# A change to a kernel

A Trainium2 kernel in raw Bass. Each change is traced through the code before it is run; then its result is given, and at the end why.

## The inputs

From the reference program:

~~~python
D_MODEL = 1024
BATCH = 1
SEQ = 512
DEPTH = 2
GRID_W = 64
CTX_LEN = 256
EPS = 1e-6
RET_HEADS = 8
RET_DV = D_MODEL // RET_HEADS
RET_DK = RET_DV // 2
RET_CHUNK = 128
ROPE_BASE = 10000.0
CONF_WIDTH = D_MODEL // 2
CONF_TAPS = 31
HY_WIDTH = D_MODEL // 2
HY_ORDER = 2
HY_SHORT_TAPS = 3
HY_BANDS = 16
HY_EMB = 2 * HY_BANDS + 1
HY_HIDDEN = 64
HY_DECAY_SHORT_PCT = 0.3
HY_DECAY_LONG_PCT = 1.5
HY_DECAY_TARGET = 1e-2
PEER_HEADS = 8
PEER_NKEYS = 128
PEER_EXPERTS = PEER_NKEYS * PEER_NKEYS
PEER_DKEY = D_MODEL // PEER_HEADS
PEER_TOPK = 16
PEER_TOKEN_BLOCK = 128
N_BRANCH = 3
OFF_Q = 0
OFF_K = OFF_Q + RET_HEADS * RET_DK
OFF_V = OFF_K + RET_HEADS * RET_DK
OFF_G = OFF_V + RET_HEADS * RET_DV
OFF_CONF = OFF_G + RET_HEADS * RET_DV
OFF_HY = OFF_CONF + 2 * CONF_WIDTH
OFF_GATE = OFF_HY + (HY_ORDER + 1) * HY_WIDTH
IN_COLS = OFF_GATE + N_BRANCH * D_MODEL
kernel_name = "hybrid_retention_conformer_hyena_peer_dit"
~~~

The reference program's inputs, by name, type and shape:

~~~text
x: float32 [1, 512, 1024]
c: float32 [1, 1024]
ctx: float32 [1, 256, 1024]
c_ctx: float32 [1024]
ada_w: float32 [2, 1024, 6144]
ada_b: float32 [2, 6144]
norm1_g: float32 [2, 1024]
norm2_g: float32 [2, 1024]
w_in: float32 [2, 1024, 8704]
ret_decay_logit: float32 [2, 2, 8]
ret_gn_g: float32 [2, 1024]
w_br_ret: float32 [2, 1024, 1024]
conf_dw_w: float32 [2, 31, 512]
conf_dw_b: float32 [2, 512]
conf_ln_g: float32 [2, 512]
conf_ln_b: float32 [2, 512]
w_br_conf: float32 [2, 512, 1024]
hy_short_w: float32 [2, 3, 1536]
hy_short_b: float32 [2, 1536]
hy_w1: float32 [2, 33, 64]
hy_b1: float32 [2, 64]
hy_freq: float32 [2, 64]
hy_w2: float32 [2, 64, 64]
hy_b2: float32 [2, 64]
hy_w3: float32 [2, 64, 2048]
hy_b3: float32 [2, 2048]
hy_bias: float32 [2, 2, 512]
w_br_hy: float32 [2, 512, 1024]
w_out: float32 [2, 1024, 1024]
peer_wq: float32 [2, 1024, 1024]
peer_keys: float32 [2, 8, 2, 128, 64]
peer_u: float32 [2, 16384, 1024]
peer_v: float32 [2, 16384, 1024]
final_g: float32 [1024]
~~~

## The kernel

This version passes the check below. Parts that the changes do not touch are left out, as marked.

~~~python
import math
from contextlib import ExitStack
import numpy as np
import concourse.bass as bass
from concourse import mybir
F32 = mybir.dt.float32
U32 = mybir.dt.uint32
F32R = mybir.dt.float32r
BF16 = mybir.dt.bfloat16
ALU = mybir.AluOpType
ACT = mybir.ActivationFunctionType
AX = mybir.AxisListType
ds = bass.ds
P = 128
# ... lines 15 to 25 left out
NK = 128
TOPK = 16
NMIX, NQ = 92, 8
LOW = -3.0e38
# ... lines 30 to 38 left out
        self.sem = stack.enter_context(nc.semaphore(name))
        self.base = 0
    def at(self, n):
        return n + self.base
    def add(self, n):
        self.base += n
def build(nc, xT, cT, ctxT, final_g, ada, mix, peer_u, peer_uv, peer_rows, peer_v, par, hw1, hw2, hw3, keys, k_mats, k_rope,
          k_dec, k_decc, k_feat_x, k_feat_c, k_win_x, k_win_c, k_dft_x, k_dft_c, out):
    stack = ExitStack()
    with stack:
        M0 = -(-(14208 + NPAR + 267) // 8) * 8
# ... lines 50 to 52 left out
        ps = stack.enter_context(nc.psum_tensor("psum", [P, 8, 512], F32))
# ... lines 54 to 56 left out
        ctx_ids_d = nc.dram_tensor("ctx_ids_scratch", (2, P, P), U32, kind="Internal").ap()
        ctx_gates_d = nc.dram_tensor("ctx_gates_scratch", (2, P, P), F32, kind="Internal").ap()
        def new(name):
            return Count(nc, stack, name)
        loaded = [new(f"weights_loaded_{k}") for k in range(4)]
        blocks_done = new("blocks_done")
        bank_free = new("bank_free")
# ... lines 64 to 66 left out
        pe_a, pe_b = new("pe_first"), new("pe_second")
# ... lines 68 to 74 left out
        score_ready, prob_ready, value_done = new("scores_ready"), new("probabilities_ready"), new("values_weighed")
        var_ready, squared, gated = new("variance_ready"), new("squares_ready"), new("heads_gated")
        rs_ready, spread_ready, normed = new("inverse_roots_ready"), new("inverse_roots_spread"), new("heads_normed")
        u_hi, v_hi = new("u_rounded"), new("v_rounded")
        u_split, v_split = new("u_split"), new("v_split")
        block_hi, block_lo = new("block_rounded"), new("block_split")
        w_gated, w_rounded, w_ready = new("w_gated"), new("w_rounded"), new("w_split")
        rows_out, columns_done = new("ada_rows_out"), new("ada_columns_done")
        root_ready = new("root_ready")
        gates_in = [new("gates_loaded_0"), new("gates_loaded_1")]
        rows_in = [new(f"expert_rows_loaded_{k}") for k in range(6)]
        gate_stored = [new("gate_half_stored_0"), new("gate_half_stored_1")]
# ... lines 87 to 92 stand in the diff
        ctx_rows_in = [new(f"ctx_rows_loaded_{k}") for k in range(6)]
        short_begun = new("short_filter_begun")
        merged_ready, merged_rounded, merged_split = new("merged_chunks_ready"), new("merged_chunks_rounded"), new("merged_chunks_split")
        chunk_rounded, u_chunk_split = new("u_chunks_rounded"), new("u_chunks_split")
        rope_in = new("rotation_tables_loaded")
        lag_in = new("lags_loaded")
        keys_in = new("keys_loaded")
        spectrum_read = new("spectrum_read")
        hyena_out, odd_out = new("hyena_channels_out"), new("odd_half_out")
        a_ready, a_free, o_done = new("hidden_ready"), new("hidden_read"), new("outputs_done")
        def flat(at, n):
            return kept[:, at:at + n] if at < M0 else arena[:, at - M0:at - M0 + n]
        def area(at, *shape):
            n = int(np.prod(shape))
            v = flat(at, n)
            if len(shape) == 2:
                v = v.rearrange("p (a b) -> p a b", b=shape[1])
            if len(shape) == 3:
                v = v.rearrange("p (a b c) -> p a b c", b=shape[1], c=shape[2])
            return v
# ... lines 113 to 175 left out
        def streamed(n, products):
            place[0] += n
            blocks_done.add(n)
            bank_free.add(products)
            for k in range(4):
                loaded[k].add(16 * n // 4)
        def pe_linear(pe, first, n, act, T):
            with pe.Fori(0, n // 4) as i:
                for k in range(4):
                    pe.wait_ge(loaded[k].sem, loaded[k].at(16 * i + (4 * first + 16)))
                    pe.wait_ge(bank_free.sem, bank_free.at(4 * i + (first + k + 1)))
# ... lines 187 to 200 left out
        def act_round(act, x, hi):
            for kc in range(x.shape[1]):
                act.activation(hi[:, kc, :], x[:, kc, :], ACT.Copy).then_inc(act_a.sem, 1)
# ... lines 204 to 208 left out
        def act_round_block(act, hi2, j, n, k):
            act.wait_ge(loaded[k % 4].sem, loaded[k % 4].at(4 * j + (16 * (k // 4) + 16)))
            act.wait_ge(blocks_done.sem, blocks_done.at(j + (k - 1)))
            act.activation(hi2[:, k % 2, :], ring[:, k % 4, :], ACT.Copy).then_inc(block_hi.sem, 1)
# ... lines 213 to 228 left out
        def skewed_after_norm(n, prepare, finish):
            for j in range(n):
                if 2 < j + 1 < n:
                    prepare(4 * ((j + 1) // 4), (j + 1) % 4)
                finish(j // 4, j % 4)
        def pe_split_block(pe, hi2, first, n0, j, k, x, T):
            pe.wait_ge(block_lo.sem, block_lo.at(j + (n0 + k + 1)))
            pe.wait_ge(bank_free.sem, bank_free.at(j + (first + k + 1)))
            for kc in range(KC):
                c = slice(kc * P, (kc + 1) * P)
                last = pe_products(pe, ps[:, k, 0:T], (hi2[:, k % 2, c], ring_lo[:, k, c]),
                                   (x[0][:, kc, :], x[1][:, kc, :]), kc == 0, kc == KC - 1)
            last.then_inc(blocks_done.sem, 1)
        def pe_split_linear(pe, hi2, first, n0, n, x, T):
            with pe.Fori(0, n // 4) as i:
                for k in range(4):
                    pe_split_block(pe, hi2, first, n0, 4 * i, k, x, T)
        def pe_linear_after_norm(pe, hi2, n, x, T):
            for j in range(2, n):
                pe_split_block(pe, hi2, 0, 0, 4 * (j // 4), j % 4, x, T)
        ctx_weight = area(M0 + 38312, P)
        ctx_id = area(M0 + 38160, P).bitcast(U32)
# ... lines 251 to 359 left out
        def act_ada(act, h):
            act.wait_ge(blocks_done.sem, blocks_done.at(2 * h + 2))
            act.activation(ada_rows[:, h % 2, :], ps[:, ADA_ROW, 256 * (h % 2):256 * (h % 2) + 256], ACT.Copy).then_inc(rows_out.sem, 1)
# ... lines 363 to 409 left out
        with nc.Block() as block:
# ... lines 411 to 426 left out
            def _(dve):
                dve.memset(eps, EPS)
                dve.memset(lt[:, 0, :], 0.0).then_inc(bank_free.sem, 4)
# ... lines 430 to 739 left out
        def stage_norm(s, norm, dst, rs):
            T = T_OF[s]
            with nc.Block() as block:
                @block.scalar
                def _(act):
                    for kc in range(KC):
                        act.activation(dst[:, kc, :], res[s][:, kc, :], ACT.Square).then_inc(act_a.sem, 1)
                    act.wait_ge(pe_a.sem, pe_a.at(1))
                    act.activation(rs, ps[:, 7, 0:T], ACT.Sqrt, bias=eps).then_inc(root_ready.sem, 1)
                    for kc in range(KC):
# ... lines 750 to 754 left out
                        else:
                            act.activation(dst[:, kc, :], dst[:, kc, :], ACT.Copy, scale=fin_g[:, kc:kc + 1])
                @block.tensor
                def _(pe):
# ... lines 759 to 761 left out
                    last.then_inc(pe_a.sem, 1)
# ... lines 763 to 771 left out
            pe_a.add(1)
            dve_a.add(KC)
        def stage_norm_split(s, norm, dst, rs, x, split, after_filters=False, beside=None):
            T = T_OF[s]
            hi, lo, hi2 = split
            with nc.Block() as block:
# ... lines 778 to 792 left out
                def _(act):
                    for kc in range(KC):
                        act.activation(dst[:, kc, :], res[s][:, kc, :], ACT.Square).then_inc(chunk_summed.sem, 1)
                    for k in range(2):
                        act_round_block(act, hi2, 0, 0, k)
                    act.wait_ge(pe_a.sem, pe_a.at(1))
# ... lines 799 to 808 left out
                    act_round_block(act, hi2, 0, 0, 2)
                @block.tensor
                def _(pe):
# ... lines 812 to 824 left out
                    last.then_inc(pe_a.sem, 1)
# ... lines 826 to 864 left out
            pe_a.add(1)
# ... lines 866 to 895 left out
        both = {s: places(s) for s in ("C", "X")}
# ... lines 897 to 900 left out
        def stage_project(s, m, full, beside=None):
            T, nt = m["T"], m["nt"]
            n_qk = 8 if full else 4
            total = 44 if full else 12
# ... lines 905 to 913 left out
            with nc.Block() as block:
                @block.sync
                def _(sp):
                    if beside == "dots":
                        sp.dma_start(ctx_rows_d[0], ctx_turned).then_inc(store_done.sem, 16)
                    load_ahead(sp, total)
                if beside:
                    assert sum(deal) + NORM_ROWS[beside] == P and sum(deal[32:]) == LATE_ROWS[beside]
                    @block.gpsimd
                    def _(pool):
                        late = P - LATE_ROWS[beside]
                        gather_ctx(pool, beside, FIRST_ROWS + 6, late)
                        pool.wait_ge(bank_free.sem, bank_free.at(32 + 4))
                        gather_ctx(pool, beside, late, P)
                @block.tensor
                def _(pe):
                    pe_linear_after_norm(pe, hi2, n_qk, (u_hi, u_lo), T)
                    with pe.Fori(0, 2) as i:
                        for k in range(4):
                            pe.wait_ge(loaded[k].sem, loaded[k].at(16 * i + (4 * n_qk + 16)))
                            pe.wait_ge(bank_free.sem, bank_free.at(4 * i + (n_qk + k + 1)))
# ... lines 935 to 942 left out
                def _(act):
                    def rounder(first, n0):
                        return lambda j, k: act_round_block(act, hi2, j + first, n0, k)
                    def sigmoid(first):
                        def finish(i, k):
                            act.wait_ge(blocks_done.sem, blocks_done.at(4 * i + (first + k + 1)))
                            act.wait_ge(bank_free.sem, bank_free.at(4 * i + (first + k + 1)))
# ... lines 950 to 953 left out
                    if beside:
                        for k in range(3, 8):
                            act_round_block(act, hi2, 0, 0, k)
                        if beside == "dots":
                            act.wait_ge(store_done.sem, store_done.at(16))
                        for k in range(2):
                            act.wait_ge(loaded[k].sem, loaded[k].at(16 * 4 + 16))
                            act.activation(hi2[:, k, :], ring[:, k, :], ACT.Copy).then_inc(block_hi.sem, 1)
                        gates = sigmoid(16)
                        for k in range(28):
                            if k < 8 or k < 16 and k % 2:
                                gates(k // 4, k % 4)
                            if k + 2 < 28:
                                act_round_block(act, hi2, 16, 8, k + 2)
                        return
                    skewed_after_norm(n_qk, rounder(0, 0), nothing)
# ... lines 970 to 975 left out
                def _(dve):
                    def rest(n0):
                        return lambda j, k: dve_rest_block(dve, hi2, j + n0, k)
                    def keep_qk(i, k):
                        dve.wait_ge(blocks_done.sem, blocks_done.at(4 * i + (k + 1)))
                        dve.tensor_copy(qk[:, ds(4 * T * i + (off + k) * T, T)], ps[:, k, 0:T]).then_inc(bank_free.sem, 1)
                    def keep_v(i, k):
# ... lines 983 to 986 left out
                        dve.scalar_tensor_tensor(v[:, :, ds(4 * P * i + k * P, P)], head_sum[:, k % 2].unsqueeze(2).broadcast_to([P, nt, P]),
                                                 -1.0 / DV, x, ALU.mult, ALU.add).then_inc(bank_free.sem, 1)
                    def keep_g(i, k):
                        dve.wait_ge(gate_ready.sem, gate_ready.at(4 * i + (k + 1)))
                        dve.tensor_tensor(g[:, ds(4 * T * i + k * T, T)], ps[:, k, 0:T], tmp[:, k, :], ALU.mult)\
                           .then_inc(bank_free.sem, 1)
                    cp_flat = m["cp"].rearrange("p a b -> p (a b)")
                    cstep = T + 2 * HALF
                    def keep_glu(i, k):
                        if k % 2:
                            dve.wait_ge(gate_ready.sem, gate_ready.at(2 * i + (8 + (k + 1) // 2)))
                            dve.tensor_tensor(cp_flat[:, ds(2 * cstep * i + (k // 2) * cstep + HALF, T)],
                                              ps[:, k - 1, 0:T], tmp[:, k, :], ALU.mult).then_inc(bank_free.sem, 2)
                    hp_flat = m["hp"].rearrange("p a b -> p (a b)")
                    hstep = T + 2
                    def keep_hp(i, k):
                        dve.wait_ge(blocks_done.sem, blocks_done.at(4 * i + (32 + k + 1)))
                        dve.tensor_copy(hp_flat[:, ds(4 * hstep * i + k * hstep + 1, T)], ps[:, k, 0:T]).then_inc(bank_free.sem, 1)
# ... lines 1005 to 1040 left out
                    else:
                        skewed_after_norm(n_qk, rest(0), keep_qk)
# ... lines 1043 to 1062 left out
            block_hi.add(total - 8)
            block_lo.add(total - 8)
            streamed(total, total)
        def stage_retention(s, m):
# ... lines 1067 to 1101 left out
            with nc.Block() as block:
# ... lines 1103 to 1110 left out
                def _(act):
                    def backward(c, h):
# ... lines 1113 to 1115 left out
                        act.activation(tables[c % 2][h], lag, ACT.Copy, scale=back_rate[:, head:head + 1])\
# ... lines 1117 to 1345 left out
        def stage_conformer(s, m):
# ... lines 1347 to 1359 left out
            with nc.Block() as block:
# ... lines 1361 to 1365 left out
                def _(pe):
                    def merge_block(i, k):
                        pe.wait_ge(loaded[k].sem, loaded[k].at(16 * i + 16))
                        pe.wait_ge(bank_free.sem, bank_free.at(4 * i + (k + 1)))
# ... lines 1370 to 1374 left out
                    def mean_of(bank, x):
                        for c in range(CT4):
                            last = pe.matmul(ps[:, bank, 0:T], mean_c, x[:, c, :], start=c == 0, stop=c == CT4 - 1)
                        last.then_inc(pe_a.sem, 1)
# ... lines 1379 to 1391 left out
                def _(act):
                    def gate(i, k):
                        act.wait_ge(blocks_done.sem, blocks_done.at(4 * i + (k + 1)))
                        act.wait_ge(bank_free.sem, bank_free.at(4 * i + (k + 1)))
# ... lines 1396 to 1406 left out
                    act.wait_ge(pe_a.sem, pe_a.at(2))
# ... lines 1408 to 1412 left out
                def _(dve):
                    def merge(i, k):
                        dve.wait_ge(blocks_done.sem, blocks_done.at(4 * i + (k + 1)))
                        dve.wait_ge(gate_ready.sem, gate_ready.at(2 * i + (k + 1) // 2))
                        dve.tensor_tensor(mg[:, ds(2 * T * i + (k // 2) * T, T)], ps[:, k, 0:T], tmp[:, k - 1, :], ALU.mult)\
                           .then_inc(bank_free.sem, 2)
# ... lines 1419 to 1438 left out
                    dve.wait_ge(pe_a.sem, pe_a.at(1))
# ... lines 1440 to 1455 left out
            pe_a.add(2)
# ... lines 1457 to 1462 left out
        def stage_hyena(s, m):
# ... lines 1464 to 1480 left out
            with nc.Block() as block:
                @block.scalar
                def _(act):
                    def keep(u):
                        act.wait_ge(pe_a.sem, pe_a.at(u + 1))
                        for b in range(ne):
                            last = act.activation(ztm[:, 2 * b:2 * b + 2, half(u)], ps[:, b, :].rearrange("p (n c) -> p n c", c=256), ACT.Copy)
                        last.then_inc(act_a.sem, 1)
                    def keep_odd(u):
                        for k in range(ne):
# ... lines 1491 to 1494 left out
                            act.activation(odd_s[:, f % 2], ps[:, 5 + 2 * (f % 2), :].rearrange("p (r c) -> p r c", r=2), ACT.Copy)                               .then_inc(odd_out.sem, 1)
# ... lines 1496 to 1512 left out
                def _(pe):
                    def turn(u):
# ... lines 1515 to 1523 left out
                        last.then_inc(pe_a.sem, 1)
# ... lines 1525 to 1619 left out
            pe_a.add(4)
# ... lines 1621 to 1628 left out
        def stage_merge_out(s, m):
# ... lines 1630 to 1638 left out
            with nc.Block() as block:
# ... lines 1640 to 1643 left out
                def _(pe):
                    def merge_block(i, n):
# ... lines 1646 to 1658 left out
                        if kind < 2:
                            pe.wait_ge(bank_free.sem, bank_free.at(12 * i + (3 * c + 1)))
# ... lines 1661 to 1674 left out
                    pe.wait_ge(bank_free.sem, bank_free.at(4 + 21))
# ... lines 1676 to 1683 left out
                    for k in range(2, 8):
                        pe_split_block(pe, hi2, OUT, OUT, 4 * (k // 4), k % 4, (mo_hi, mo_lo), T)
                @block.scalar
                def _(act):
# ... lines 1688 to 1693 left out
                    def round_merged(c):
                        act.wait_ge(merged_ready.sem, merged_ready.at(c + 1))
                        act.activation(mo_hi[:, c, :], m["merged"][:, c, :], ACT.Copy).then_inc(merged_rounded.sem, 1)
                    act_round_block(act, hi2, 0, 0, 0)
                    for kc in range(KC):
                        act.activation(u_hi[:, kc, :], m["u"][:, kc, :], ACT.Copy).then_inc(chunk_rounded.sem, 1)
                    act_round_block(act, hi2, 0, 0, 1)
                    act_round(act, m["hc"], hc_hi)
                    act_round(act, z, z_hi)
                    for i in range(2):
                        for n in range(12):
                            if 12 * i + n > 0:
                                act_round_block(act, hi2, 12 * i, 0, n + 1)
# ... lines 1707 to 1709 left out
                    act_round_block(act, hi2, OUT, 0, 1)
                    round_merged(7)
                    for k in range(2, 8):
                        act_round_block(act, hi2, OUT, 0, k)
                @block.vector
                def _(dve):
                    def merge(i, c):
# ... lines 1717 to 1720 left out
                        last.then_inc(bank_free.sem, 3)
# ... lines 1722 to 1730 left out
                    def add_out(k):
                        dve.wait_ge(blocks_done.sem, blocks_done.at(OUT + k + 1))
                        x = res_flat[s][:, T * k:T * k + T]
                        dve.scalar_tensor_tensor(x, ps[:, k % 4, 0:T], mod[:, 16 + k, SEG[s]:SEG[s] + 1], x, ALU.mult, ALU.add)\
                           .then_inc(bank_free.sem, 1)
# ... lines 1736 to 1753 left out
                        add_out(k)
                        if k + 2 < 8:
                            dve_rest_block(dve, hi2, OUT, k + 2)
            gate_ready.add(16)
            for c in (merged_ready, merged_rounded, merged_split, chunk_rounded, u_chunk_split):
                c.add(KC)
            act_a.add(8)
            dve_a.add(2)
            block_hi.add(OUT + 8)
            block_lo.add(OUT + 8)
            streamed(OUT + 8, OUT + 8)
# ... lines 1765 to 1770 stand in the diff
                    sp.dma_start(keys_sb.rearrange("p a b -> p (a b)"), keys[l]).then_inc(keys_in.sem, 16)
# ... lines 1772 to 1787 stand in the diff
            streamed(8, 8)
        def mixer(l, s):
            m = both[s]
            beside = None if s == "C" else "dots" if l < DEPTH - 1 else "adds"
            stage_norm_split(s, 0, m["u"], area(M0 + 8192, T_OF[s]), area(M0 + 8704, KC, T_OF[s]), m["project_split"],
                             s == "C" or l > 0, beside)
            stage_project(s, m, True, beside)
            if beside == "adds":
                stage_merge_ctx()
                stage_norm_split("C", 0, late_ctx["u"], area(late_ctx["rest"], CTX), area(M0 + 18552, KC, CTX),
                                 late_ctx["project_split"])
                stage_project("C", late_ctx, False)
            stage_retention(s, m)
            stage_conformer(s, m)
            stage_hyena(s, m)
            stage_merge_out(s, m)
        TOK = SEQ + CTX
        ht = {"X": area(M0, KC, SEQ), "C": area(M0 + 4096, KC, CTX)}
        gate_half = [area(M0 + 12288 + 8192 * h, NK, 64) for h in range(2)]
# ... lines 1807 to 1812 stand in the diff
        TD_OF = [TD if l != HALVED else TD - P // 2 for l in range(DEPTH)]
        row_id = [area(7808 + 128 * g, P).bitcast(U32) for g in range(2)]
        gate_in = area(M0 + 38144, P)
        ctx_ids = [area(M0 + 19576, P).bitcast(U32), ctx_id]
        ctx_gates = [area(M0 + 19704 + 128 * t, P) for t in range(2)]
        ctx_turned = area(M0 + 18552, D)
        row_ids = area(7808, P // 2, 3).bitcast(U32)
        half_ids, half_gates = area(M0 + 38160, P).bitcast(U32), area(M0 + 38312, P)
        half_ids_in, half_gates_in = area(8000, P // 2).bitcast(U32), area(8064, P // 2)
        fold = area(8128, P // 2)
        def slot_gate(l):
            return area(M0 + 37888, P // 2, 3) if l == HALVED else area(M0 + 37888, P, 2)
        def stage_select(l, s, with_ada):
            T = T_OF[s]
            dense = DENSE if s == "X" else 0
# ... lines 1828 to 1836 stand in the diff
            half_f = area(small + 2304, 2, 8, TOPK)
            picked = area(small + 2560, 3, 128)
            row_f = area(small + 2944, 128)
            total = area(small + 3328, 8)
            picked_t = area(small, 3, 128)
            weight = picked_t[:, 2, :]
            a = M0 + 6144
            PAIRS = 7 * TOPK
            by_row = area(a + 4096, 8, PAIRS).rearrange("p h (r c) -> p h r c", c=TOPK)
            swapped, shift = area(small + 384, 128), area(small + 2944, 128)
            sc, sc2, cand = area(a, 8, 2, NK), area(a + 2048, 8, 2, NK), area(a + 4096, 8, PAIRS)
            cand2 = area(a, 8, PAIRS)
            hot = [area(at, 2, 4, NK) for at in (M0 + 4096, M0 + 5120, a + 5120)]
            hot_i, hot_j = ([x[:, n] for x in hot] for n in range(2))
            q3 = qp[:, 0:8 * T].rearrange("p (h t) -> p h t", t=T)
            iota16 = iota[:, 0:TOPK].unsqueeze(1).unsqueeze(1).broadcast_to([P, 16, TOPK, TOPK])
# ... lines 1853 to 1862 left out
            with nc.Block() as block:
# ... lines 1864 to 1870 left out
                            sp.dma_start(ring[:, k % 4, :], source).then_inc(loaded[k % 4].sem, 16)
                    for n in range(nt):
                        if with_ada:
                            load(n, 0, 7)
                        if halved and n == dense:
                            sp.wait_ge(half_picked.sem, half_picked.at(1))
                            for to, x in ((half_ids_in, half_ids), (half_gates_in, half_gates)):
                                for r in range(2):
                                    sp.dma_start(to[64 * r:64 * r + 64, :], x[64:P, 64 * r:64 * r + 64]).then_inc(half_in.sem, 16)
                        if with_ada:
                            load(n, 7, 12)
                @block.tensor
# ... lines 1883 to 1890 stand in the diff
                        last.then_inc(pe_a.sem, 1)
                    def turn(t):
                        pe.wait_ge(dve_a.sem, dve_a.at(t + 1))
                        for n in range(3):
                            last = pe.transpose(ps[:, 4, n * P:(n + 1) * P], picked[:, n, :], ident)
                        last.then_inc(pe_c.sem, 1)
                    def gates(t, n):
                        pe.wait_ge(equal_ready.sem, equal_ready.at(CHUNKS * t + n + 1))
                        pe.wait_ge(weighted.sem, weighted.at(CHUNKS * t + n + 1))
                        if CHUNKS * t + n >= 2:
                            pe.wait_ge(act_b.sem, act_b.at(CHUNKS * t + n - 1))
                        for q in range(4):
                            last = pe.matmul(ps[:, n % 2, q * P:(q + 1) * P], hot_j[n % 3][:, q, :], hot_i[n % 3][:, q, :],
# ... lines 1904 to 1911 stand in the diff
                        for h in range(6):
                            pe_ada(pe, h)
                    scores(1, 1)
                    for n in range(1, nt):
                        if n <= dense:
                            turn(n - 1)
                        if n + 1 < nt:
                            scores(n + 1, 0)
                        if n > dense and n + 1 < nt:
                            scores(n + 1, 1)
                        if n <= dense:
                            for k in range(chunks_of(n - 1)):
                                gates(n - 1, k)
                                if k == last_exponent(n) and n + 1 < nt:
                                    scores(n + 1, 1)
                                if with_ada and 5 <= k < 29 and k % 4 == 1:
                                    pe_ada(pe, 6 * n + k // 4 - 1)
                    if with_ada:
                        pe_ada(pe, 24)
                @block.scalar
# ... lines 1932 to 1938 stand in the diff
                        act.wait_ge(dve_c.sem, dve_c.at(n + 1))
                        act.activation(best, best, ACT.Exp).then_inc(act_a.sem, 1)
                    def weigh(t, n):
                        act.wait_ge(equal_ready.sem, equal_ready.at(CHUNKS * t + n + 1))
                        if both_16(n):
                            act.activation(hot_j[n % 3], hots_16[n % 3][:, 1].rearrange("p n t -> p t n"), ACT.Copy)
                        for q in range(4):
                            at = 4 * n + q
                            last = act.activation(hot_i[n % 3][:, q, :], hots_16[n % 3][:, 0, :, q], ACT.Copy, scale=weight[:, at:at + 1])
                        last.then_inc(weighted.sem, 1)
                    def store(t, half):
                        act.wait_ge(act_b.sem, act_b.at(CHUNKS * t + 16 * half + 16))
                        at = P * t + 64 * half
                        if halved:
                            at = 0 if t == dense - 1 else at + P // 2
                        act.dma_start(gate_d[:, :, at:at + 64].rearrange("i p t -> p i t"), gate_half[half]).then_inc(gate_stored[half].sem, 16)
                    def keep(t, n):
                        half, at = n // 16, 4 * (n % 16)
                        if at == 0:
                            act.wait_ge(gate_stored[half].sem, gate_stored[half].at(16 * t))
# ... lines 1959 to 1965 stand in the diff
                    exponentials(0)
                    copy_scores(1)
                    for n in range(1, nt):
                        if n > dense:
                            exponentials(n)
                            if n + 1 < nt:
                                copy_scores(n + 1)
                            continue
                        act.wait_ge(turned.sem, turned.at(n))
                        for k in range(chunks_of(n - 1)):
                            weigh(n - 1, k)
# ... lines 1977 to 1982 left out
                            if k == last_exponent(n):
                                exponentials(n)
                                if n + 1 < nt:
                                    copy_scores(n + 1)
# ... lines 1987 to 1989 left out
                def _(dve):
                    def hots(t, first, end):
                        if t < 0 or t >= dense:
                            return
                        if t == dense - 1:
                            first, end = (min(chunks_of(t), -(-3 * n * chunks_of(t) // (2 * CHUNKS))) for n in (first, end))
                        for n in range(first, end):
                            if n == 0:
                                dve.wait_ge(pe_c.sem, pe_c.at(t + 1))
                                dve.wait_ge(pe_b.sem, pe_b.at(CHUNKS * t))
                                dve.tensor_copy(picked_t.rearrange("p a b -> p (a b)"), ps[:, 4, 0:384])
                                dve.tensor_copy(picked_16.rearrange("p a b -> p (a b)"), ps[:, 4, 0:256])
                                dve.drain().then_inc(turned.sem, 1)
                            dve.wait_ge(pe_b.sem, pe_b.at(max(0, CHUNKS * t + n - 2)))
                            at, parts = slice(4 * n, 4 * n + 4), 2 if both_16(n) else 1
                            last = dve.tensor_tensor(hots_16[n % 3][:, 0:parts], iota_16.unsqueeze(1).broadcast_to([P, parts, NK, 4]),
                                                     picked_16[:, 0:parts, at].unsqueeze(2).broadcast_to([P, parts, NK, 4]), ALU.is_equal)
                            if not both_16(n):
# ... lines 2008 to 2021 stand in the diff
                                hots(o, 1, 2)
                        dve.drain()
                        for h in range(8):
                            for r in range(2):
                                dve.match_replace(sc2[:, h, r, :], top[:, h, r, 0:8], sc[:, h, r, :], LOW)
                                dve.max_index(top_u[:, h, r, 0:8], top[:, h, r, 0:8], sc[:, h, r, :])
                            hots(o, 2 + h, 3 + h)
                        dve.drain()
                        for h in range(8):
                            for r in range(2):
                                dve.max(top[:, h, r, 8:16], sc2[:, h, r, :])
                            if h % 4 == 3:
                                hots(o, 10 + h // 4, 11 + h // 4)
                        dve.drain()
                        for h in range(8):
                            for r in range(2):
# ... lines 2038 to 2043 stand in the diff
                                          top[:, :, 1, 0:3].unsqueeze(3).broadcast_to([P, 8, 3, TOPK - 4]), ALU.add)
                        dve.drain()
                        hots(o, 15, 16)
                        dve.tensor_copy(top_halves, top_u.rearrange("p h r a -> p r h a"))
                        for h in range(8):
                            dve.max(best[:, h, 0:8], cand[:, h, :])
                            if h % 4 == 3:
                                hots(o, 16 + h // 4, 17 + h // 4)
                        dve.drain()
                        for h in range(8):
                            dve.match_replace(cand2[:, h, :], best[:, h, 0:8], cand[:, h, :], LOW)
                            dve.max_index(best_u[:, h, 0:8], best[:, h, 0:8], cand[:, h, :])
                            if h % 2 == 1:
                                hots(o, 18 + h // 2, 19 + h // 2)
                        dve.drain()
                        for h in range(8):
                            dve.max(best[:, h, 8:16], cand2[:, h, :])
                            if h % 4 == 3:
                                hots(o, 22 + h // 4, 23 + h // 4)
                        dve.drain()
                        for h in range(8):
                            dve.max_index(best_u[:, h, 8:16], best[:, h, 8:16], cand2[:, h, :])
                            if h % 4 == 3:
                                hots(o, 24 + h // 4, 25 + h // 4)
                        dve.tensor_copy(total, best[:, :, 0])
                        dve.drain()
                        dve.tensor_tensor(best, best, total.unsqueeze(2).broadcast_to([P, 8, TOPK]), ALU.subtract)\
# ... lines 2071 to 2075 left out
                        hots(o, 26, 28)
# ... lines 2077 to 2089 left out
                        places = half_f.rearrange("p r h k -> p (r h) k").unsqueeze(3).broadcast_to([P, 16, TOPK, TOPK])
                        listed = top_halves.rearrange("p r h a -> p (r h) a").unsqueeze(2).broadcast_to([P, 16, TOPK, TOPK])
                        dve.tensor_tensor(match_halves, places, iota16, ALU.is_equal)
                        dve.drain()
                        hots(o, 28, 30)
                        dve.tensor_tensor(match_halves, match_halves, listed, ALU.mult)
                        dve.drain()
                        hots(o, 30, 32)
# ... lines 2098 to 2101 left out
                        dve.tensor_tensor(picked[:, 0:2, :].rearrange("p r (h k) -> p (r h) k", k=TOPK), match_halves[:, :, :, 0],
# ... lines 2103 to 2105 left out
                        dve.tensor_reduce(total, best, AX.X, ALU.add)
                        dve.drain()
                        dve.reciprocal(total, total)
                        dve.drain()
                    def weights(out):
                        return dve.tensor_tensor(out, best, total.unsqueeze(2).broadcast_to([P, 8, TOPK]), ALU.mult)
                    if with_ada:
                        dve_ada_begin(dve)
                    dve.memset(by_row[:, :, 4:7, 0:4], LOW)
                    if dense:
                        dve.tensor_copy(iota_16, iota.unsqueeze(2).broadcast_to([P, NK, 4]))
                    for n in range(dense):
                        pick(n)
                        weights(picked[:, 2, :].rearrange("p (h k) -> p h k", k=TOPK)).then_inc(dve_a.sem, 1)
                        if halved and n == dense - 1:
                            weights(half_gates.rearrange("p (h k) -> p h k", k=TOPK))
# ... lines 2122 to 2125 left out
                    for n in range(dense, nt):
                        t = gathered[n - dense]
                        pick(n)
                        if halved:
                            dve.tensor_tensor(slot_gate(l).rearrange("p (h a) c -> p h a c", h=8)[:, :, :, 0:2],
                                              best.rearrange("p h (a c) -> p h a c", c=2),
                                              total.unsqueeze(2).unsqueeze(3).broadcast_to([P, 8, 8, 2]), ALU.mult)
                        else:
                            gate_to = slot_gate(l)[:, :, 0] if s == "X" else ctx_gates[t]
                            weights(gate_to.rearrange("p (h k) -> p h k", k=TOPK))
                        dve.scalar_tensor_tensor(row_f, picked[:, 0, :], float(NK), picked[:, 1, :], ALU.mult, ALU.add)
                        dve.drain()
                        row_to = row_ids[:, :, 0:2] if halved else row_id[0] if s == "X" else ctx_ids[t]
                        dve.tensor_scalar(row_to, row_f.rearrange("p (a c) -> p a c", c=2) if halved else row_f, float(l * NK * P), None,
                                          ALU.add)
                    if with_ada:
                        dve_ada(dve)
            chunks = sum(chunks_of(t) for t in range(dense))
            for half, c in enumerate(gate_stored):
                c.add(16 * (dense - (1 if halved and half else 0)))
# ... lines 2146 to 2156 stand in the diff
            turned.add(dense)
            dve_a.add(dense)
            dve_c.add(nt)
            if with_ada:
                counted_ada()
        h_hi = split_tensor("h_hi", M0 + 28672, KC, TD)
        h_lo = split_tensor("h_lo", M0 + 31744, KC, TD)
        u_lo = [split_tensor(f"u_lo_{k}", at, 1, 1024) for k, at in enumerate((6144, 8192))]
        v_lo = split_tensor("v_lo", M0 + 25984, 2, 1024)
        u_ring_hi = split_tensor("u_ring_hi", M0 + 34816, 2, 1024)
        v_ring_hi = split_tensor("v_ring_hi", M0 + 12288, 2, 1024)
# ... lines 2168 to 2176 left out
        match_halves = nc.alloc_sbuf_tensor_at("match_halves", [P, 16, TOPK, TOPK], BF16, offset=sb_at + 4 * (M0 + 8192))[:, :, :, :]
# ... lines 2178 to 2181 left out
        top_halves = nc.alloc_sbuf_tensor_at("top_halves", [P, 2, 8, TOPK], BF16, offset=sb_at + 4 * (small + 512))[:, :, :, :]
        query_split = {s: (split_tensor("q_hi" + s, M0 + 6144, KC, T_OF[s]), split_tensor("q_lo" + s, at, KC, T_OF[s]),
                           split_tensor("q_ring_hi" + s, M0 + 10240, 2, 1024)) for s, at in (("X", M0 + 12288), ("C", M0 + 8192))}
        def stage_split(l):
# ... lines 2186 to 2188 left out
            with nc.Block() as block:
# ... lines 2190 to 2199 left out
                def _(act):
                    for kc in range(KC):
                        act.activation(h_hi[:, kc, T % P:T], ht["X"][:, kc, 0:T - T % P], ACT.Copy).then_inc(act_a.sem, 1)
                    if not two:
                        act.activation(h_hi[:, :, 0:T % P], ht["X"][:, :, T - T % P:T], ACT.Copy).then_inc(act_a.sem, 1)
                    for half in range(2):
                        act.wait_ge(gate_stored[half].sem, gate_stored[half].at(0))
                    act.wait_ge(pe_a.sem, pe_a.at(1))
                    act.activation(h_rows[0], ps[:, 0:2, :].rearrange("p a b -> p (a b)"), ACT.Copy)
                    if not two:
                        act.wait_ge(pe_a.sem, pe_a.at(2))
                        act.activation(h_rows[1], ps[:, 2:4, :].rearrange("p a b -> p (a b)"), ACT.Copy)
                @block.tensor
                def _(pe):
                    for kc in range(KC):
                        last = pe.transpose(ps[:, kc // 4, (kc % 4) * P:(kc % 4 + 1) * P], ht["X"][:, kc, TD:SEQ], ident)
                    last.then_inc(pe_a.sem, 1)
                    if not two:
# ... lines 2218 to 2221 left out
                        last.then_inc(pe_a.sem, 1)
# ... lines 2223 to 2247 left out
            pe_a.add(1 if two else 2)
# ... lines 2249 to 2252 left out
        def stage_experts(l):
# ... lines 2254 to 2276 left out
            with nc.Block() as block:
# ... lines 2278 to 2354 left out
                def _(act):
                    def round_u(b, k):
# ... lines 2357 to 2359 left out
                        act.activation(u_ring_hi[:, k % 2, :], ring[:, k % 2, :], ACT.Copy).then_inc(u_hi.sem, 1)
                    def round_v(b, k):
# ... lines 2362 to 2364 left out
                        act.activation(v_ring_hi[:, k % 2, :], ring[:, 2 + k % 2, :], ACT.Copy).then_inc(v_hi.sem, 1)
# ... lines 2366 to 2370 left out
                    def round_w(b, k):
# ... lines 2372 to 2374 left out
                        if halved:
                            act.activation(w_parts[:, k % 2, T:TD], w[:, k % 2, 0:P // 2], ACT.Copy)
                        act.activation(w_parts[:, k % 2, 0:T], w[:, k % 2, 0:T], ACT.Copy).then_inc(w_rounded.sem, 1)
# ... lines 2378 to 2464 left out
        def stage_merge_experts(l):
# ... lines 2466 to 2468 left out
            with nc.Block() as block:
# ... lines 2470 to 2477 left out
                def _(act):
                    for q in range(DENSE):
                        act.activation(dense_rows[q], ps[:, 2 * q:2 * q + 2, :].rearrange("p a b -> p (a b)"), ACT.Copy)\
                           .then_inc(act_a.sem, 1)
                @block.tensor
                def _(pe):
                    pe.wait_ge(act_a.sem, act_a.at(DENSE))
                    for n, (s, tiles) in enumerate(parts):
                        for kc in range(KC):
# ... lines 2487 to 2496 left out
                            last.then_inc(pe_a.sem, 1)
                @block.vector
                def _(dve):
                    for n, (s, tiles) in enumerate(parts):
                        for kc in range(KC):
                            dve.wait_ge(pe_a.sem, pe_a.at(KC * n + kc + 1))
# ... lines 2503 to 2508 left out
            pe_a.add(KC * len(parts))
            dve_a.add(KC * len(parts))
        def stage_merge_ctx():
            with nc.Block() as block:
                @block.tensor
                def _(pe):
                    for kc in range(KC):
                        pe.transpose(ps[:, kc, 0:P], ctx_out[:, kc * P:(kc + 1) * P], ident).then_inc(pe_a.sem, 1)
                @block.vector
                def _(dve):
                    for kc in range(KC):
                        dve.wait_ge(pe_a.sem, pe_a.at(kc + 1))
                        x = res["C"][:, kc, P:CTX]
                        dve.scalar_tensor_tensor(x, ps[:, kc, 0:P], late_gate[:, kc:kc + 1], x, ALU.mult, ALU.add)
            pe_a.add(KC)
        def choose(l, s):
            stage_norm_split(s, 1, ht[s], area(small, T_OF[s]), area(M0 + 16384, KC, T_OF[s]), query_split[s])
            def keep(dve, i, k):
                T = T_OF[s]
                return dve.tensor_copy(qp[:, ds(4 * T * i + k * T, T)], ps[:, k, 0:T])
# ... lines 2529 to 2656 left out
~~~

## The check

Each version is built for the chip and then run in the instruction-level simulator with its race detector on. The run must end, and the outputs must be finite and agree with the reference within bounds. A version can fail by a data race, a semaphore race, a deadlock, NaN or inf, wrong values, a read of memory that it has not written, or a refusal by the build. The simulator fills memory that was never written with NaN and refuses most reads of bytes that still belong to an earlier tile.

## Change 1, to the kernel above

~~~diff
--- before.py
+++ after.py
@@ -87,6 +87,7 @@
         weighted, equal_ready = new("weighted_hots_ready"), new("equal_hots_ready")
         pe_c, turned = new("pe_third"), new("picks_turned")
         scores_kept = new("score_halves_kept")
+        first_scored, first_kept = new("first_tile_scored"), new("first_tile_scores_kept")
         half_picked, half_in = new("half_tile_picked"), new("half_tile_slots_loaded")
         rows_free, dots_ready, gelu_ready = new("expert_rows_free"), new("dots_ready"), new("small_gelu_ready")
         ctx_in, ctx_free, ctx_gelu = new("ctx_slots_loaded"), new("ctx_rows_free"), new("ctx_gelu_ready")
@@ -1765,6 +1766,7 @@
         def stage_query(s, split, evacuate, l):
             T = T_OF[s]
             x_hi, x_lo, hi2 = split
+            queries = qp[:, 0:8 * T].rearrange("p (h t) -> p h t", t=T)
             with nc.Block() as block:
                 @block.sync
                 def _(sp):
@@ -1772,16 +1774,61 @@
                     load_ahead(sp, 8)
                 @block.tensor
                 def _(pe):
-                    pe_linear_after_norm(pe, hi2, 8, (x_hi, x_lo), T)
+                    def first_scores(h):
+                        pe.wait_ge(bank_free.sem, bank_free.at(4 + h + 1))
+                        pe.matmul(ps[:, 4 + h // 2, (h % 2) * 256:(h % 2) * 256 + 256], queries[:, h, 0:P], keys_sb[:, h, :],
+                                  start=True, stop=True).then_inc(first_scored.sem, 1)
+                    for j in range(2, 8):
+                        pe_split_block(pe, hi2, 0, 0, 4 * (j // 4), j % 4, (x_hi, x_lo), T)
+                        if j == 2:
+                            pe.wait_ge(keys_in.sem, keys_in.at(16))
+                            first_scores(0)
+                        first_scores(j - 1)
+                    first_scores(7)
                 @block.scalar
                 def _(act):
-                    skewed_after_norm(8, lambda j, k: act_round_block(act, hi2, j, 0, k), lambda i, k: None)
+                    def copy_first(h):
+                        act.wait_ge(first_scored.sem, first_scored.at(h + 1))
+                        act.activation(first_sc[:, h].rearrange("p a b -> p (a b)"), ps[:, 4 + h // 2, (h % 2) * 256:(h % 2) * 256 + 256],
+                                       ACT.Copy).then_inc(first_kept.sem, 1)
+                    def copies(i, k):
+                        j = 4 * i + k
+                        if j == 3:
+                            copy_first(0)
+                        if j >= 3:
+                            copy_first(j - 2)
+                    skewed_after_norm(8, lambda j, k: act_round_block(act, hi2, j, 0, k), copies)
+                    copy_first(6)
+                    copy_first(7)
                 @block.vector
                 def _(dve):
                     def keep(i, k):
                         dve.wait_ge(blocks_done.sem, blocks_done.at(4 * i + (k + 1)))
                         evacuate(dve, i, k).then_inc(bank_free.sem, 1)
+                        if 4 * i + k >= 3:
+                            listed(4 * i + k - 3)
+                    def listed(n):
+                        if n < 8:
+                            dve.wait_ge(first_kept.sem, first_kept.at(n + 1))
+                        dve.drain()
+                        for r in range(2):
+                            if n < 8:
+                                dve.max(top[:, n, r, 0:8], first_sc[:, n, r, :])
+                            if 0 <= n - 1 < 8:
+                                h = n - 1
+                                dve.match_replace(first_sc2[:, h, r, :], top[:, h, r, 0:8], first_sc[:, h, r, :], LOW)
+                                dve.max_index(top_u[:, h, r, 0:8], top[:, h, r, 0:8], first_sc[:, h, r, :])
+                            if 0 <= n - 2 < 8:
+                                h = n - 2
+                                dve.max(top[:, h, r, 8:16], first_sc2[:, h, r, :])
+                            if 0 <= n - 3 < 8:
+                                h = n - 3
+                                dve.max_index(top_u[:, h, r, 8:16], top[:, h, r, 8:16], first_sc2[:, h, r, :])
                     skewed_after_norm(8, lambda j, k: dve_rest_block(dve, hi2, j, k), keep)
+                    for n in range(5, 11):
+                        listed(n)
+            first_scored.add(8)
+            first_kept.add(8)
             block_hi.add(8)
             block_lo.add(8)
             keys_in.add(16)
@@ -1807,6 +1854,10 @@
         qp = area(M0 + 28672, 8 * SEQ)
         keys_sb = area(M0 + 32768, 8, 256)
         small = M0 + 34816
+        first_sc, first_sc2 = area(M0 + 20480, 8, 2 * NK), area(M0 + 22528, 8, 2 * NK)
+        first_sc, first_sc2 = (x.rearrange("p h (r k) -> p h r k", k=NK) for x in (first_sc, first_sc2))
+        top = area(small + 1024, 8, 2, TOPK)
+        top_u = area(small + 1280, 8, 2, TOPK).bitcast(U32)
         DENSE = 3
         TD = DENSE * P
         HALVED = 1
@@ -1828,9 +1879,6 @@
             gathered = [3] if s == "X" else [0, 1]
             nt = dense + len(gathered)
             CHUNKS = 32
-            top = area(small + 1024, 8, 2, TOPK)
-            top_i = area(small + 1280, 8, 2, TOPK)
-            top_u = top_i.bitcast(U32)
             best = area(small + 1792, 8, TOPK)
             best_u = area(small + 1920, 8, TOPK).bitcast(U32)
             half_u = area(small + 2048, 2, 128).bitcast(U32)
@@ -1883,8 +1931,8 @@
                 def _(pe):
                     def scores(n, half):
                         t = tile_of(n)
-                        if 2 * n + half > 0:
-                            pe.wait_ge(scores_kept.sem, scores_kept.at(2 * n + half))
+                        if 2 * (n - 1) + half > 0:
+                            pe.wait_ge(scores_kept.sem, scores_kept.at(2 * (n - 1) + half))
                         for h in range(4 * half, 4 * half + 4):
                             last = pe.matmul(ps[:, 2 + (h % 4) // 2, (h % 2) * 256:(h % 2) * 256 + 256], q3[:, h, P * t:P * t + P],
                                              keys_sb[:, h, :], start=True, stop=True)
@@ -1904,8 +1952,6 @@
                                              start=True, stop=True)
                         last.then_inc(pe_b.sem, 1)
                     pe.wait_ge(keys_in.sem, keys_in.at(0))
-                    scores(0, 0)
-                    scores(0, 1)
                     scores(1, 0)
                     if with_ada:
                         pe.wait_ge(ada_begun.sem, ada_begun.at(1))
@@ -1932,7 +1978,7 @@
                 def _(act):
                     def copy_scores(n):
                         for half in range(2):
-                            act.wait_ge(pe_a.sem, pe_a.at(2 * n + half + 1))
+                            act.wait_ge(pe_a.sem, pe_a.at(2 * (n - 1) + half + 1))
                             act.activation(sc[:, 4 * half:4 * half + 4].rearrange("p a b c -> p (a b c)"),
                                            ps[:, 2:4, :].rearrange("p a b -> p (a b)"), ACT.Copy).then_inc(scores_kept.sem, 1)
                     def exponentials(n):
@@ -1959,7 +2005,6 @@
                         act.wait_ge(pe_b.sem, pe_b.at(CHUNKS * t + n + 1))
                         act.activation(gate_half[half][:, :, at:at + 4], ps[:, n % 2, :].rearrange("p (t i) -> p i t", t=4), ACT.Copy)\
                            .then_inc(act_b.sem, 1)
-                    copy_scores(0)
                     if with_ada:
                         for h in range(6):
                             act_ada(act, h)
@@ -2008,14 +2053,12 @@
                                 last = dve.tensor_tensor(hot_j[n % 3], iota4, picked_t[:, 1, at].unsqueeze(2).broadcast_to([P, 4, NK]),
                                                          ALU.is_equal)
                             last.then_inc(equal_ready.sem, 1)
-                    def pick(n):
+                    def list_keys(n):
                         o = n - 1
-                        hots(o, 0, 1)
-                        dve.wait_ge(scores_kept.sem, scores_kept.at(2 * n + 1))
-                        dve.memset(total, 0.0)
+                        dve.wait_ge(scores_kept.sem, scores_kept.at(2 * (n - 1) + 1))
                         for h in range(8):
                             if h == 4:
-                                dve.wait_ge(scores_kept.sem, scores_kept.at(2 * n + 2))
+                                dve.wait_ge(scores_kept.sem, scores_kept.at(2 * (n - 1) + 2))
                             for r in range(2):
                                 dve.max(top[:, h, r, 0:8], sc[:, h, r, :])
                             if h == 4:
@@ -2038,6 +2081,12 @@
                                 dve.max_index(top_u[:, h, r, 8:16], top[:, h, r, 8:16], sc2[:, h, r, :])
                             if h % 2 == 1 and h > 1:
                                 hots(o, 11 + h // 2, 12 + h // 2)
+                    def pick(n):
+                        o = n - 1
+                        hots(o, 0, 1)
+                        dve.memset(total, 0.0)
+                        if n > 0:
+                            list_keys(n)
                         dve.tensor_tensor(by_row[:, :, 0:4, :], top[:, :, 0, 0:4].unsqueeze(3).broadcast_to([P, 8, 4, TOPK]),
                                           top[:, :, 1, :].unsqueeze(2).broadcast_to([P, 8, 4, TOPK]), ALU.add)
                         dve.tensor_tensor(by_row[:, :, 4:7, 4:], top[:, :, 0, 4:].unsqueeze(2).broadcast_to([P, 8, 3, TOPK - 4]),
@@ -2146,11 +2195,11 @@
             if halved:
                 half_picked.add(1)
                 half_in.add(64)
-            pe_a.add(2 * nt)
+            pe_a.add(2 * (nt - 1))
             pe_b.add(chunks)
             pe_c.add(dense)
             act_a.add(nt)
-            scores_kept.add(2 * nt)
+            scores_kept.add(2 * (nt - 1))
             act_b.add(chunks)
             weighted.add(chunks)
             equal_ready.add(chunks)
~~~

### Trace

1. Hunks in order.
- New counters `first_scored`, `first_kept`.
- `queries`: a view of `qp` as [P, 8, T].
- `stage_query`: PE adds `first_scores(h)` into PSUM banks 4 to 7. ACT adds `copy_first(h)` into `first_sc`. DVE adds `listed(n)` over `top`, `top_u`, `first_sc`, `first_sc2`. Both counters `.add(8)`.
- `first_sc` at M0+20480, `first_sc2` at M0+22528, 2048 words each; `top`, `top_u` move outward at the same addresses.
- Local `top`, `top_i`, `top_u` removed.
- `scores`: wait index becomes `2 * (n - 1) + half`.
- `scores(0, 0)`, `scores(0, 1)` removed.
- `copy_scores` waits on `2 * (n - 1) + half + 1`.
- `copy_scores(0)` removed.
- `pick` split; `list_keys(n)` only for n > 0, `memset(total)` moved ahead.
- `pe_a`, `scores_kept` add `2 * (nt - 1)`.

2. PE wait `bank_free.at(4 + h + 1)`. Is query block h evacuated at that value? `pe_split_block` waits `bank_free.at(j + first + k + 1)`: block 0 needs 1, met by the starting credit of 4 (`then_inc(bank_free.sem, 4)`), and block 4 needs 5, which is keep(0) done. So 5+h means keep(h) done, and `queries[:, h, 0:P]`, written by `evacuate` at `(4i + k) * T`, is complete. For h=7 the value is 12 = 4 + 8 keeps. `keys_in.at(16)` precedes `keys_in.add(16)`, so it waits on this stage's key load. Both matmul inputs are ordered.

3. Is there a wait cycle? `skewed_after_norm(8, ...)` prepares block j+1 for j = 2..6, then finishes j.
- PE order: B2, s0, s1, B3, s2, B4, s3, B5, s4, B6, s5, B7, s6, s7.
- ACT order: round3, round4, copy0, copy1, round5, copy2, round6, copy3, round7, copy4, copy5, copy6, copy7.
- DVE order: keep0, keep1, rest3, keep2, rest4, keep3, listed0, rest5, keep4, listed1, rest6, keep5, listed2, rest7, keep6, listed3, keep7, listed4, listed5..10.

round4 waits `blocks_done.at(3)`, which is B2. B5 needs rest5, which follows listed0 (copy0, s0) and round5 (after copy1, s1; needs B3). B7 needs rest7, after listed2 (copy2) and round7 (after copy3, s3, issued before B5). copy5 needs s5, which needs keep5, reached before rest7. s7 needs keep7, after listed3 (copy3). Every dependency points to earlier work, and 8 increments meet each `.add(8)`; no deadlock appears.

4. PSUM placement. `ps[:, 4 + h // 2, (h % 2) * 256 : +256]`: h=0 bank 4 columns 0:256, h=1 bank 4 columns 256:512, h=2,3 bank 5, h=4,5 bank 6, h=6,7 bank 7. Each output is 256 fp32, within one bank. The query blocks use `ps[:, k]`, banks 0 to 3, so DVE's evacuation touches other banks. A second `start=True` in a bank clears bits and leaves data, and nothing accumulates here, so values would survive that.

5. Can ACT read a bank while PE writes its other half? `copy_first(h)` waits only `first_scored.at(h + 1)`; `first_scores(h)` waits only on `bank_free`. PE never waits on `first_kept`.
- Bank 4: copy0 reads columns 0:256 after `first_scored` ≥ 1. s1 writes columns 256:512 and raises the count to 2. Is s1 indirectly complete before copy0? ACT's earlier waits are round3 (`blocks_done.at(2)`) and round4 (`blocks_done.at(3)`, B2), both issued on PE before s1. Is copy0 complete before s1? s1 waits on keep1, which DVE runs before any wait on `first_kept`. Neither direction is ordered.
- Bank 5: copy2 follows round5, whose wait `blocks_done.at(4)` is B3; s3 comes after B4. s3 waits on keep3 (value 8), and B4 on rest4; both precede listed0, so no copy lies behind them. Unordered.
- Bank 6: copy4 follows round7, waiting `blocks_done.at(6)`, B5; s5 comes after B6. s5 waits on keep5, behind listed1 (copy1) and rest6, whose round6 follows copy2. Unordered.
- Bank 7: copy6 waits for count 7; s7 waits on keep7, behind listed3 (copy3). copy6 is released by s6 while s7 is next on PE. Unordered.

The Trainium skill, "PSUM — Partial Sum Buffer", states that a TensorE write and a ScalarE read on one bank and quadrant at once raise `PSUM_COLLISION` even at disjoint columns, and that guards go by bank. Both instructions cover all 128 partitions. The old `copy_scores` waited on `pe_a`, raised by the last of four matmuls, and PE waited on `scores_kept` before rewriting banks 2 and 3; the new code has no such pairing. This is a bank conflict, first possible between copy0 and s1.

6. `listed` on DVE. Within `listed(n)`: `max` writes `top[:, n, r, 0:8]`; `match_replace` and `max_index` for n-1 read `top[:, n-1, r, 0:8]`, written one call earlier; `max` for n-2 reads `first_sc2[:, n-2]` from one call earlier; `max_index` for n-3 reads `top[:, n-3, r, 8:16]` likewise. `dve.drain()` opens each call, so each read-after-write crosses a drain. Calls run n = 0..10, and n=10 finishes h=7. `first_sc[:, n]` is covered by `first_kept.at(n + 1)`. All of `top` and `top_u` is written before `pick(0)` in the next block.

7. SBUF placement. `first_sc` spans M0+20480..22528, `first_sc2` to M0+24576. For "X" the norm's `area(M0 + 16384, KC, 512)` ends at M0+20480 with KC = 8. `qp` starts at M0+28672; the printed query splits start at M0+6144, 8192, 10240 and 12288. `gate_half[1]` starts at M0+20480 but is filled in `stage_select`, after this stage. `area(small, T)` ends at small+512, below `top` at small+1024. The printed ACT section of `stage_split` waits for both `gate_stored` counters; the calls that place it between an earlier gate store and these writes are left out.

8. Tile identity. `queries[:, h, 0:P]` is token tile 0, while the removed call used `tile_of(0)`. The definition of `tile_of` is left out. The line `at = 0 if t == dense - 1 else at + P // 2` under `halved` does not settle it.

9. `stage_select` counts, nt = 4 for "X" and 2 for "C". `scores(1, 0)` has no wait and raises `pe_a` to 1; `copy_scores(1)` waits 1 and 2; `scores(1, 1)` waits `scores_kept.at(1)`; `scores(3, 1)` waits 5; totals are 6 = 2·3. `list_keys(1)` waits 1 and 2. The removed `copy_scores(0)` takes only its `pe_a` waits along. `copy_scores(1)` follows `exponentials(0)`, whose `dve_c.at(1)` wait keeps `sc` writes behind that point of `pick(0)`. `memset(total)` is still followed by drains before `tensor_copy(total, ...)`. The renumbering is consistent.

10. Weighing. Counts, DVE ordering and the renumbered waits hold, and no cycle was found. The missing order of step 5 exists on every schedule, in all four banks, during the first `stage_query`. A wrong tile from step 8 is unproven and would show only in final values. The forecast is a data race: ACT's read of bank 4 in `copy_first(0)` against PE's write in `first_scores(1)`, with banks 5 to 7 repeating it.

Verdict before the run: it fails with a data race (chance of passing: 17 in 100).

### Result

The version failed with a data race.

~~~text
PsumBankConflict: PSUM bank conflict (core 0): Activation READ(psum) and the earlier PE WRITE(psum) both use PSUM bank 4, partitions 0-31, and nothing orders them: the earlier instruction is PE instruction #2455 and engine Activation is only synchronized with PE instructions through #2454.
Prior Instruction I-4757 :  PE Matmult wait:S[bank_free]>=98 out=[dt.float32@psum_set+2304:[[4096, 128], [1, 256]]] in=[dt.float32@arena_set+33024:[[38440, 128], [1, 256]], dt.float32@arena_set+28928:[[38440, 128], [1, 128]]] start_tensor_calc=True stop_tensor_calc=True tile_size=(128, 128) tile_position=(0, 0)  update:S[first_tile_scored]++1
Current Instruction I-4909 : ACT Activation wait:S[first_tile_scored]>=1 out=[dt.float32@arena_set+20480:[[38440, 128], [1, 256]]] in=[dt.float32@psum_set+2048:[[4096, 128], [1, 256]], 0, 1, 0] func=ActivationFunctionType.Copy  update:S[first_tile_scores_kept]++1
~~~

## Trying a fix

Step 5 found this: the message pairs `copy_first(0)` (offset +2048, bank 4 columns 0:256) with `first_scores(1)` (+2304), released by `bank_free` 98. A `first_kept` wait before every odd head supplies the missing order in banks 4 to 7 and keeps their layout.

~~~diff
--- before.py
+++ after.py
@@ -1777,4 +1777,6 @@
                     def first_scores(h):
                         pe.wait_ge(bank_free.sem, bank_free.at(4 + h + 1))
+                        if h % 2:
+                            pe.wait_ge(first_kept.sem, first_kept.at(h))
                         pe.matmul(ps[:, 4 + h // 2, (h % 2) * 256:(h % 2) * 256 + 256], queries[:, h, 0:P], keys_sb[:, h, :],
                                   start=True, stop=True).then_inc(first_scored.sem, 1)
~~~

Heads 1, 3, 5 and 7 now write only after the copy of the head before them in their bank. The new waits need copies 0, 2, 4 and 6, which stand behind rounds needing at most B2, B3, B5 and B5, all issued earlier on PE, so no cycle arises. Counts stay at 8. What remains is a hidden fault, likeliest in left-out lines: what lives at M0+20480, or what `tile_of(0)` returns. Chance of passing: 83 in 100.

The patched version passed the check.

The pass confirms that the added wait orders each pair in banks 4 to 7 and closes no wait cycle; the patched version was not run on a chip. It cures the fault and keeps the change. It gives up the overlap of an odd head's matmul, and the PE work queued behind it, with the preceding copy. Raising ACT's wait to `first_scored.at(h + 2)` for even heads is another place, untried.

## Why change 1 failed

The deciding rule comes from the Trainium skill, "PSUM — Partial Sum Buffer": two engines in one bank and quadrant collide even at disjoint columns. On a chip (not run) an overlap would raise `PSUM_COLLISION` and could give the reader wrong data. Before the change `scores` packed banks the same way, but `pe_a` rose only on the last of four matmuls and `scores_kept` gated the rewrite.

The trace in hindsight. The forecast was right, and for the real cause. Step 5 decided it. Its banks 5 to 7 repeat that fault; the message does not reach them, and the patched version orders them with the same wait.

Steps 7 and 8 rested on left-out lines, and step 7 took KC = 8 unprinted. The patched version keeps the bank placement and adds only one conditional wait. Its pass therefore settles, for the simulator, the `gate_half[1]` overlap, the `tile_of(0)` doubt, the absence of a cycle in step 3 and the renumbered counts of step 9.

To carry over. When a change puts two matmul outputs in one PSUM bank on the same 32-partition quadrant and another engine copies each out after its own increment, check by bank and quadrant, not by column, that each copy is ordered against the matmul writing the other output.
